# A change to a kernel

A Trainium2 kernel in raw Bass. Each change is traced through the code before it is run; then its result is given, and at the end why.

## The inputs

From the reference program:

~~~python
D_MODEL = 1024
BATCH = 1
SEQ = 256
DEPTH = 1
HEAD_DIM = 64
DIL_PAIRS = ((128, 1), (512, 4), (2048, 16))
DIL_HEADS_PER_GROUP = 4
DIL_HEADS = DIL_HEADS_PER_GROUP * len(DIL_PAIRS)
DIL_WIDTH = DIL_HEADS * HEAD_DIM
DIL_OUT_WIDTH = DIL_HEADS_PER_GROUP * HEAD_DIM
SWA_WINDOW = 128
SWA_Q_HEADS = 8
SWA_KV_HEADS = 2
SWA_Q_WIDTH = SWA_Q_HEADS * HEAD_DIM
SWA_KV_WIDTH = SWA_KV_HEADS * HEAD_DIM
ROPE_THETA = 500000.0
ROPE_DIM = HEAD_DIM // 4
D_FF = 4 * D_MODEL
BLOCK = 128
EPS = 1e-6
NEG = -1e30
IN_SIZES = (DIL_WIDTH, DIL_WIDTH, DIL_WIDTH, SWA_Q_WIDTH, SWA_KV_WIDTH, SWA_KV_WIDTH, D_MODEL, D_MODEL)
IN_WIDTH = sum(IN_SIZES)
DEPTH_2 = 2
MIX_WIDTH = D_MODEL
DIFF_WIDTH = MIX_WIDTH // 2
DIFF_HEADS = DIFF_WIDTH // (2 * HEAD_DIM)
SWA_WIDTH = MIX_WIDTH - DIFF_WIDTH
SWA_Q_HEADS_2 = SWA_WIDTH // HEAD_DIM
SWA_GROUP = SWA_Q_HEADS_2 // SWA_KV_HEADS
WINDOW = 128
D_FF_2 = ((8 * D_MODEL // 3 + 127) // 128) * 128
ROPE_THETA_2 = 10000.0
LN_EPS = 1e-5
def setup_inputs(seed=0):
    out = dict(first_inputs(seed))
    for name, value in second_inputs(seed + 1).items():
        if name != "x":
            out[name + "_2"] = value
    return out
def setup_inputs(seed=0):
    import zlib
    import numpy as np
    out = dict(_drawn_inputs(seed))
    spreads = {}
    factors = {'ln1_g': 8.0,
     'q_norm_a': 8.0,
     'k_norm_a': 8.0,
     'q_norm_b': 8.0,
     'k_norm_b': 8.0,
     'sinks': 64.0,
     'ln2_g': 9.488,
     'diff_lambda_2': 2.891,
     'diff_subln_g_2': 8.0,
     'swa_sink_2': 64.0}
    for name, (base, spread) in spreads.items():
        noise = np.random.default_rng([zlib.crc32(name.encode()), seed]).standard_normal(out[name].shape)
        drawn = base * np.exp(spread * noise) if base else spread * noise
        out[name] = __import__('jax').numpy.asarray(drawn.astype(out[name].dtype))
    for name, factor in factors.items():
        out[name] = (out[name] * factor).astype(out[name].dtype)
    return out
~~~

## The kernel

This version passes the check below. Parts that the changes do not touch are left out, as marked.

~~~python
import math
from contextlib import ExitStack
import numpy as np
import concourse.bass as bass
from concourse import mybir
P = 128
TOK = 256
TT = TOK // P
DM = 1024
KD = DM // P
HD = 64
N1 = 5120
DIL_W = 768
DIL_G, DIL_SLOTS = 3, 4
# ... lines 15 to 27 left out
ROPES = ROPE1 + ROPE2
# ... lines 29 to 34 left out
BW = 512
UB = 4 * BW
# ... lines 37 to 43 left out
DIL_ORDER = (0, 2, 1)
# ... lines 45 to 48 left out
FFN_S = FF2 // FFN_H
# ... lines 50 to 52 left out
U_MLP = U_WOUT1 + 4
U_LAYER = U_MLP + 4 * MLP_S
L_PROJ = 3 * FFN_S
L_WOUT = L_PROJ + P_ALL
L_FFN2 = L_WOUT + 4
L_UNITS = L_FFN2 + 3 * FFN_S
U_ALL = U_LAYER + LAYERS * L_UNITS
# ... lines 60 to 62 left out
QK1_BANKS, QK2_BANKS = 9, 7
HALF = UNITS // 2
# ... lines 65 to 75 left out
ATT_HI = {0: 6, 2: 7, 4: 8, 6: 9, 8: 10, 10: 11, 16: 12, 17: 13, 19: 14}
# ... lines 77 to 79 left out
ATT_ROPES = {0: (P_DQ, 0), 2: (P_DQ, 1), 4: (P_DK, 0), 6: (P_DK, 1)}
# ... lines 81 to 94 left out
FIRST_RING, RING = (0, 1, 2, 3, 4), (2, 3, 5, 6, 0, 1)
SLOT_OF = [FIRST_RING[u % 5] if u < U_MLP else RING[(u - U_MLP) % 6] for u in range(U_ALL)]
def earlier(u):
    return max((v for v in range(u) if SLOT_OF[v] == SLOT_OF[u]), default=None)
def turn_of(u):
    return sum(SLOT_OF[v] == SLOT_OF[u] for v in range(u + 1))
EARLIER = [earlier(u) for u in range(U_ALL)]
TURN = [turn_of(u) for u in range(U_ALL)]
# ... lines 103 to 109 left out
def build(nc, x, positions, ln1_g, w_in, q_norm_a, k_norm_a, q_norm_b, k_norm_b, sinks, w_branch_a,
# ... lines 111 to 127 left out
    with ctx:
# ... lines 129 to 134 left out
        KB = 1024
# ... lines 136 to 145 left out
        raw = [sb(f"raw{j}", [P, UB], at=a) for j, a in enumerate(raw_at)]
        wlo = [sb(f"wlo{j}", [P, UB], F32R, at=a) for j, a in enumerate(raw_at)]
        whi = [sb(f"whi{j}", [P, UB], F32R, at=a) for j, a in enumerate(hi_at)]
# ... lines 149 to 158 left out
        qkt1 = sb("qkt1", [P, QK1_TILES, TOK], at=at_att + 24 * KB)
# ... lines 160 to 200 left out
        part = little("part", [P, TT, ROPES])
# ... lines 202 to 206 left out
        sums = little("sums", [P, TT, 2])
# ... lines 208 to 233 left out
        ps = ctx.enter_context(nc.psum_tensor("ps", [P, 8, BW], F32))
        loaded = [sem(f"loaded{j}") for j in range(len(raw))]
# ... lines 236 to 242 left out
        hi_done = sem("hi_done")
# ... lines 244 to 272 left out
        qk_out = sem("qk_out")
        s_ready = sem("s_ready")
        top_ready = sem("top_ready")
# ... lines 276 to 304 left out
        def load(sp, u, dst, src):
            if EARLIER[u] is not None:
                sp.wait_ge(used, EARLIER[u] + 1)
            sp.dma_start(dst, src).then_inc(loaded[SLOT_OF[u]], 32)
        def rows_of(u, k=4):
            return raw[SLOT_OF[u]][:, :].rearrange("p (k n) -> p k n", k=k)
# ... lines 311 to 313 left out
        def load_rows(sp, u, src):
            load(sp, u, rows_of(u, 2), src)
        def load_columns(sp, u, w, col):
            load(sp, u, rows_of(u, KD), w[:, :, col:col + BW // 2])
        def load_ffn_in(sp, u, w, s):
# ... lines 319 to 322 left out
            for j in range(2):
                if EARLIER[u + j] is not None:
                    sp.wait_ge(used, EARLIER[u + j] + 1)
                for c in range(2):
                    sp.dma_start(rows_of(u + j)[:, :, c * FFN_H:(c + 1) * FFN_H],
                                 w[:, 4 * j:4 * j + 4, c * FF2 + s * FFN_H:c * FF2 + (s + 1) * FFN_H]
                                 ).then_inc(loaded[SLOT_OF[u + j]], 16)
        def load_branch_b(sp, u, j):
            if EARLIER[u] is not None:
                sp.wait_ge(used, EARLIER[u] + 1)
            for r in range(KV):
                sp.dma_start(rows_of(u, 2)[r * HD:(r + 1) * HD, :, :],
                             wb_r[r, :, 2 * j:2 * j + 2, :]).then_inc(loaded[SLOT_OF[u]], 16)
        def load_window_rows(sp, u, l, col):
            if EARLIER[u] is not None:
                sp.wait_ge(used, EARLIER[u] + 1)
            for r in range(KV):
                row = BW + r * 4 * HD
                sp.dma_start(rows_of(u)[r * HD:(r + 1) * HD, :, :],
                             w_out_2[l, row:row + 4 * HD, col:col + BW].rearrange("(g d) n -> d g n", d=HD)
                             ).then_inc(loaded[SLOT_OF[u]], 16)
# ... lines 344 to 362 left out
        def _(sp):
# ... lines 364 to 366 left out
            sp.dma_start(rows_of(0)[:, 2:4, :], w_in_r[:, 2:4, 0:BW]).then_inc(loaded[SLOT_OF[0]], 32)
            sp.dma_start(xres[:, 1, :], x_r[:, 1, :]).then_inc(x_loaded[1], 16)
            sp.dma_start(rows_of(1)[:, 0:2, :], w_in_r[:, 4:6, 0:BW]).then_inc(half_loaded[1], 16)
            sp.dma_start(rows_of(1)[:, 2:4, :], w_in_r[:, 6:8, 0:BW]).then_inc(loaded[SLOT_OF[1]], 32)
# ... lines 371 to 391 left out
            for l in range(LAYERS):
                u, n = U_LAYER + L_UNITS * l, XT1 + 4 * l
                load_ffn(sp, u, 0, l, n)
                load_strip(sp, u + L_PROJ + P_SQ, w_in2_r[l], SQ2)
                load(sp, u + L_PROJ + P_SKV, rows_of(u + L_PROJ + P_SKV, KD), w_in2_r[l][:, :, SK2:SK2 + 2 * KV * HD])
                load_strip(sp, u + L_PROJ + P_DQ, w_in2_r[l], 0)
                load_strip(sp, u + L_PROJ + P_DK, w_in2_r[l], DK2)
                load_strip(sp, u + L_PROJ + P_DV, w_in2_r[l], DV2)
# ... lines 400 to 404 left out
            for t in range(TT):
                for h in range(2):
                    cols = slice(h * BW, (h + 1) * BW)
                    sp.wait_ge(xt_src, 4 * (XT1 + 4 * LAYERS) + 2 * t + h + 1)
                    sp.dma_start(out_r[:, t, cols], xres[:, t, cols]).then_inc(stored, 16)
            sp.wait_ge(stored, 32 * TT)
        def scaled_hi(act, u, blocks):
            j = SLOT_OF[u]
            for b in blocks:
                cols, k = slice(b * BW, (b + 1) * BW), 4 * (u % 2) + b
                m = act.activation(whi[j][:, cols], raw[j][:, cols], ACT.Copy, scale=g_cols[:, k:k + 1])
            return m
        def scaled_lo(dve, u, blocks):
            j = SLOT_OF[u]
            for b in blocks:
                cols, k = slice(b * BW, (b + 1) * BW), 4 * (u % 2) + b
                m = dve.scalar_tensor_tensor(wlo[j][:, cols], raw[j][:, cols], g_cols[:, k:k + 1],
                                             whi[j][:, cols].bitcast(F32), ALU.mult, ALU.subtract)
            return m
        def block_hi(act, k):
            u, b = k // 4, k % 4
            if b == 0:
                act.wait_ge(half_loaded[u], 16)
            elif b == 2:
                act.wait_ge(loaded[SLOT_OF[u]], 32)
            scaled_hi(act, u, (b,)).then_inc(block_rounded if b < 3 else hi_done, 1)
        def wait_block(eng, blocks, units, k):
            u, b = k // 4, k % 4
            if b < 3:
                eng.wait_ge(blocks, 3 * u + b + 1)
            else:
                eng.wait_ge(units, u + 1)
        def block_lo(dve, k):
            u, b = k // 4, k % 4
            wait_block(dve, block_rounded, hi_done, k)
            scaled_lo(dve, u, (b,)).then_inc(block_rest if b < 3 else lo_done, 1)
        def split_hi(act, u):
            j = SLOT_OF[u]
            act.wait_ge(loaded[j], 32 * TURN[u])
            if u < U_BRANCH:
                scaled_hi(act, u, range(4)).then_inc(hi_done, 1)
                return
            act.activation(whi[j][:, :], raw[j][:, :], ACT.Copy).then_inc(hi_done, 1)
        def split_lo(dve, u):
            j = SLOT_OF[u]
            dve.wait_ge(hi_done, u + 1)
            if u < U_BRANCH:
                scaled_lo(dve, u, range(4)).then_inc(lo_done, 1)
                return
            dve.tensor_tensor(wlo[j][:, :], raw[j][:, :], whi[j][:, :].bitcast(F32), ALU.subtract).then_inc(lo_done, 1)
        def split_lo_half(dve, u, h):
            j, part = SLOT_OF[u], slice(h * UB // 2, (h + 1) * UB // 2)
            dve.wait_ge(hi_done, u + 1)
            if u < U_BRANCH:
                m = scaled_lo(dve, u, (2 * h, 2 * h + 1))
            else:
                m = dve.tensor_tensor(wlo[j][:, part], raw[j][:, part], whi[j][:, part].bitcast(F32), ALU.subtract)
            if h == 1:
                m.then_inc(lo_done, 1)
            return m
        def rotate(eng, x1, x2, cos, sin, t1, t2, t3, t4):
            eng.tensor_tensor(t1, x1, cos, ALU.mult)
            eng.tensor_tensor(t2, x2, sin, ALU.mult)
            eng.tensor_tensor(t3, x2, cos, ALU.mult)
            eng.tensor_tensor(t4, x1, sin, ALU.mult)
            eng.drain()
            eng.tensor_tensor(x1, t1, t2, ALU.subtract)
            return eng.tensor_tensor(x2, t3, t4, ALU.add)
        def rsqrt(pool, dst, src, scale, eps, done):
            pool.tensor_scalar(dst, src, scale, eps, ALU.mult, ALU.add)
            pool.drain()
            pool.tensor_tensor(dst, dst, half[:, 0:dst.shape[-1]], ALU.pow).then_inc(done, 1)
        def norm_pool(pool, q):
            for t in range(TT):
                pool.wait_ge(var_ready, 2 * q + t + 1)
                rsqrt(pool, lrs[:, t:t + 1], mv[:, t, 1:2], 1.0 / DM, EPS2 / ALPHA ** 2, lrs_ready)
        def rms_pool(pool, i):
            for t in range(TT):
                pool.wait_ge(rms_sum, 2 * i + t + 1)
                rsqrt(pool, lrs[:, t:t + 1], mv[:, t, 1:2], 1.0 / DM, EPS1, rms_rstd)
        @block.gpsimd
        def _(pool):
            pool.memset(ident[:, :], 0.0)
# ... lines 488 to 544 left out
        def xt_act(act, n, tiles=KD, toks=range(TT), banks=XT_BANKS, halves=range(2)):
            for t in toks:
                for b in halves:
                    m = min(4, tiles - 4 * b)
                    act.wait_ge(xt_tr, 4 * n + 2 * t + b + 1)
                    act.activation(xt_hi[:, 4 * b:4 * b + m, t * P:(t + 1) * P], xt_bank(banks, t, b, m),
                                   ACT.Copy).then_inc(xt_hi_done, 1)
        def paired(ap, heads):
            return ap.rearrange("p (g r d) -> p r g d", r=KV, d=HD)[:, heads // 4]
        def read_strip(act, done, parts, banks, func, scale):
            act.wait_ge(used, done)
            for t in range(TT):
                for col, width, dst in parts:
                    src, d = ps[:, banks[t], col:col + width], dst(t)
                    if len(d.shape) == 3:
                        src = src.rearrange("p (g d) -> p g d", d=HD)
                    m = act.activation(d, src, func, scale=scale[:, t:t + 1])
                m.then_inc(proj_out, 1)
        def read_proj1(act, s):
# ... lines 564 to 569 left out
            elif c < KB1 < c + BW:
                parts = [heads(0, 4), plain(KB1 - c, BW)]
            elif s == 0:
                parts = [plain(0, BW // 2)] + [swapped(BW // 2, i) for i in range(4)]
            elif s == 2:
# ... lines 575 to 579 left out
            read_strip(act, 2 * s + 2, parts, (2 * (s % 2), 2 * (s % 2) + 1), ACT.Copy, lrs)
# ... lines 581 to 593 left out
        def read_qk(act, events):
            for e in events:
                m = min(2, QK1_TILES - 2 * e)
                act.wait_ge(qk_tr, e + 1)
                act.activation(qkt1[:, 2 * e:2 * e + m, :],
                               ps[:, qk_bank(e), 0:m * TOK].rearrange("p (k n) -> p k n", k=m),
                               ACT.Copy).then_inc(qk_out, 1)
        scores1 = ps[:, 2:4, :].rearrange("p b n -> p (b n)")
# ... lines 602 to 605 left out
        def unit1(u):
            return (2 * (u // 4) + u % 2, u // 2 % 2) if u < HALF else ((u - HALF) % 4, (u - HALF) // 4)
        def pair_place(a, u):
            h, t = unit1(u)
            tok = slice(t * P, (t + 1) * P)
# ... lines 611 to 613 left out
        def width_of(u):
            return (DIL_G if u < HALF else KV) * P * (unit1(u)[1] + 1)
        def exps(act, u):
            act.wait_ge(top_ready, u + 1)
# ... lines 618 to 628 left out
            g = unit1(u)[0]
# ... lines 630 to 633 left out
        def read_pt(act, u):
# ... lines 635 to 638 left out
            act.activation(ptb1[u % 2][:, 0:w], turned1(u)[:, 0:w], ACT.Copy).then_inc(pt_out, 1)
        def pair_act(act, u):
            act.wait_ge(o_ready, u + 2)
            dst, src = pair_place(0, u)
            act.activation(dst, src, ACT.Copy).then_inc(pair_hi, 1)
# ... lines 644 to 656 left out
        def layer_exps(act, l, f):
            act.wait_ge(top_ready, UNITS * (l + 1) + f + 1)
            i, e = f % 4, ebuf_of(f)
            for r in range(KV):
                if f < HALF:
                    n, src = TOK + 1, e[:, r, 0:TOK + 1]
                else:
                    n, src = TOK, layer_set(f)[:, r, :]
                m = act.activation(e[:, r, 0:n], src, ACT.Exp, bias=ntop[:, i, r:r + 1], accum_out=den[:, i, r:r + 1])
            m.then_inc(e_ready, 1)
        def layer_read_pt(act, l, f):
            if f < HALF:
                act.wait_ge(pt_ready, UNITS * (l + 1) + f + 1)
                act.activation(ptb2[f % 2][:, :], turned2(f), ACT.Copy).then_inc(pt_out, 1)
            else:
                act.wait_ge(pt_ready, UNITS * (l + 1) + f + 2)
                act.activation(maps[:, f - HALF:f - HALF + 2, :], turned2(f).rearrange("p (f n) -> p f n", n=TOK),
                               ACT.Copy).then_inc(pt_out, 2)
        def out_place(f):
            return ps[:, (7, 3, 7, 6)[(f - HALF) // 2], f % 2 * P:(f % 2 + 1) * P]
        def window_out_act(act, l, f):
            act.wait_ge(o_ready, UNITS * (l + 1) + f + 2)
            act.activation(ot_hi[:, 4 + f // 2, :], ps[:, 7, 0:TOK], ACT.Copy).then_inc(o_act, 2)
# ... lines 680 to 683 left out
        def layer_read_qk(act, l, e, bank, tile, m):
            act.wait_ge(qk_tr, QK1_BANKS + QK2_BANKS * l + e + 1)
            act.activation(qkt2[:, tile:tile + m, :], ps[:, bank, 0:m * TOK].rearrange("p (k n) -> p k n", k=m),
                           ACT.Copy).then_inc(qk_out, 1)
        def read_window_v(act, l, t):
            act.wait_ge(rope_read, 8 * l + 3 + t)
            act.activation(proj2[:, t, SV2:SV2 + KV * HD], ps[:, 6 + t, KV * HD:2 * KV * HD], ACT.Copy).then_inc(v_read, 1)
        def read_diff_v(act, l, u, t):
            if t == 0:
                act.wait_ge(dv_tile, l + 1)
            else:
                act.wait_ge(used, u + L_PROJ + P_ALL)
            act.activation(proj2[:, t, DV2:DV2 + BW], ps[:, t, :], ACT.Copy).then_inc(v_read, 1)
        def heads_act(act, n, t):
            act.wait_ge(xt_tr, 4 * n + 2 * t + 2)
            act.activation(ot_hi[:, 0:4, t * P:(t + 1) * P], ps[:, 2 + t, :].rearrange("p (k n) -> p k n", k=4),
                           ACT.Copy).then_inc(xt_hi_done, 2)
# ... lines 701 to 721 left out
        def ht_act(act, g, ffn):
            k = (FFN_H if ffn else BW) // P
            for t in range(TT):
                act.wait_ge(hid_tr, hid_turns(g) + t + 1)
                act.activation(ht_hi[0][:, 0:k, t * P:(t + 1) * P],
                               ps[:, HID_BANKS[t], 0:k * P].rearrange("p (k n) -> p k n", k=k),
                               ACT.Copy).then_inc(ht_hi_done, 1)
# ... lines 729 to 731 left out
        def ffn_act(act, u, g, f, after):
            for j in range(2):
                split_hi(act, u + ffn_up(1) + j)
            act.activation(scratch[:, :], ident[:, 0:1], ACT.Silu)
            hidden_act(act, g, u + ffn_up(0) + 1, True)
            split_hi(act, u + ffn_down(0))
            ht_act(act, g, True)
            for s in range(1, FFN_S - 1):
                split_hi(act, u + ffn_up(s + 1))
                gate_act(act, g + s)
                split_hi(act, u + ffn_up(s + 1) + 1)
                split_hi(act, u + ffn_down(s))
                act.wait_ge(hid_ready, 2 * (g + s) + 2)
                act.activation(ht_hi[s % 2][:, 0:2, :], hidden2, ACT.Copy).then_inc(ht_hi_done, 2)
            e = FFN_S - 1
            split_hi(act, u + ffn_down(e))
            for v in after:
                split_hi(act, v)
            gate_act(act, g + e)
            for k in range(2):
                act.wait_ge(hid_ready, 2 * (g + e) + k + 1)
                act.activation(ht_hi[e % 2][:, k, :], hidden2[:, k, :], ACT.Copy).then_inc(ht_hi_done, 1)
        @block.scalar
        def _(act):
# ... lines 756 to 768 left out
            act.wait_ge(loaded[SLOT_OF[2]], 32 * TURN[2])
            scaled_hi(act, 2, (0, 1)).then_inc(block_rounded, 1)
            scaled_hi(act, 2, (2, 3)).then_inc(hi_done, 1)
            for s in range(S1_SOLID):
                if s == 1:
                    split_hi(act, 2 * s + 2)
                    read_proj1(act, s - 1)
                elif s > 1:
                    read_proj1(act, s - 1)
                    split_hi(act, 2 * s + 2)
                split_hi(act, 2 * s + 3)
                if s == 0:
                    rms_act(act, 0)
                if s == 3:
                    act.wait_ge(ang_ready, 1)
                    act.activation(sinb[:, :, :], ang[:, :, :], ACT.Sin)
                    act.activation(cosb[:, :, :], part[:, :, :], ACT.Sin).then_inc(trig_ready, 1)
# ... lines 786 to 791 left out
            split_hi(act, 2 * S1_GATES + 4)
# ... lines 793 to 795 left out
            for i in range(UNITS + 3):
# ... lines 797 to 813 left out
                if i in STEP_HI:
                    split_hi(act, STEP_HI[i])
            split_hi(act, U_WOUT1 + 1)
            xt_act(act, 1, toks=(0,))
            split_hi(act, U_WOUT1 + 2)
            xt_act(act, 1, toks=(1,))
            split_hi(act, U_WOUT1 + 3)
            split_hi(act, mlp_up(0))
            rms_act(act, 1, (0,))
            split_hi(act, mlp_up(0) + 1)
# ... lines 824 to 826 left out
            for j in range(2):
                split_hi(act, mlp_up(1) + j)
            hidden_act(act, 0, mlp_up(0) + 1, False)
            split_hi(act, mlp_down(0))
            ht_act(act, 0, False)
            split_hi(act, mlp_down(0) + 1)
            for s in range(1, MLP_S):
                for j in range(2):
                    if s < MLP_S - 1:
                        split_hi(act, mlp_up(s + 1) + j)
                    act.wait_ge(hid_ready, 2 * s + j + 1)
                    act.activation(ht_hi[s % 2][:, 2 * j:2 * j + 2, :], hidden4[:, 2 * j:2 * j + 2, :],
                                   ACT.Copy).then_inc(ht_hi_done, 1)
                for j in range(2):
                    split_hi(act, mlp_down(s) + j)
            for j in range(2):
                split_hi(act, U_LAYER + j)
            xt_act(act, XT1)
            for l in range(LAYERS):
                u, g, n = U_LAYER + L_UNITS * l, MLP_S + 2 * FFN_S * l, XT1 + 4 * l
                ffn_act(act, u, g, 2 * l, (u + L_PROJ, u + L_PROJ + 1))
                norm_act(act, 3 * l, 0)
                xt_act(act, n + 1, toks=(0,))
                norm_act(act, 3 * l, 1)
                split_hi(act, u + L_PROJ + 2)
                xt_act(act, n + 1, toks=(1,))
                for v in (3, 4, 5):
                    split_hi(act, u + L_PROJ + v)
                act.activation(scratch[:, :], ident[:, 0:1], ACT.Exp)
                for e in range(2):
                    layer_read_qk(act, l, e, 2 + e, 8 + 2 * e, 2)
                for t in range(TT):
                    read_window_v(act, l, t)
                layer_read_qk(act, l, 2, 4, 12, 1)
                for i in range(STEPS):
                    if i == VALUES_0:
                        read_diff_v(act, l, u, 0)
                    if i == VALUES_1:
                        read_diff_v(act, l, u, 1)
                    if i == HEADS_0 + 1:
                        heads_act(act, n + 2, 0)
                    if i < HALF and i in ATT_HI:
                        split_hi(act, u + L_PROJ + ATT_HI[i])
                    if i in WINDOW_OUTS:
                        window_out_act(act, l, WINDOW_OUTS[i])
                    for f in PT_READS.get(i, ()):
                        layer_read_pt(act, l, f)
                    if i in DIFF_TURNS:
                        layer_read_pt(act, l, DIFF_TURNS[i])
                    if i in (TURN_DQ, TURN_DK - 1):
                        e = 3 if i == TURN_DQ else 5
                        for j in range(2):
                            layer_read_qk(act, l, e + j, 4 + j, 2 * (e + j - 3), 2)
                    if i < HALF:
                        layer_exps(act, l, i)
                    if i in DIFF_SCORES:
                        for j in range(2):
                            layer_exps(act, l, DIFF_SCORES[i] + j)
                    if i in DIFF_OUTS:
                        for j in range(2):
                            layer_out_act(act, l, DIFF_OUTS[i] + j)
                    if i >= HALF and i in ATT_HI:
                        split_hi(act, u + L_PROJ + ATT_HI[i])
                heads_act(act, n + 2, 1)
                for t in range(TT):
                    norm_act(act, 3 * l + 1, t)
                    xt_act(act, n + 3, toks=(t,), banks=XT_BANKS_MIX)
                last = l == LAYERS - 1
                ffn_act(act, u + L_FFN2, g + FFN_S, 2 * l + 1, () if last else (u + L_UNITS, u + L_UNITS + 1))
                for t in range(TT):
                    norm_act(act, 3 * l + 2, t)
                    if not last:
                        xt_act(act, n + 4, toks=(t,))
        def xt_dve(dve, n, tiles=KD, toks=range(TT), banks=XT_BANKS, halves=range(2)):
            for t in toks:
                for b in halves:
                    m = min(4, tiles - 4 * b)
                    ks, tok = slice(4 * b, 4 * b + m), slice(t * P, (t + 1) * P)
                    dve.wait_ge(xt_hi_done, 4 * n + 2 * t + b + 1)
                    dve.tensor_tensor(xt_lo[:, ks, tok], xt_bank(banks, t, b, m),
                                      xt_hi[:, ks, tok].bitcast(F32), ALU.subtract).then_inc(xt_lo_done, 1)
        def maxima(dve, u):
            if u >= 3:
                dve.wait_ge(pt_ready, u - 2)
            dve.wait_ge(s_ready, u + 1 if u < HALF else u - u % 2 + 2)
            i, e, s = u % 4, ebuf1[u % 3], scores1
            if u < HALF:
                w = width_of(u)
                n = w // DIL_G
                dve.tensor_tensor_reduce(e[:, 0:w].rearrange("p (g n) -> p g n", g=DIL_G),
                                         s[:, 0:DIL_G * TOK].rearrange("p (g n) -> p g n", g=DIL_G)[:, :, 0:n],
                                         mask[:, 0:DIL_G, TOK - n:TOK], SCALE, -3e38, ALU.add, ALU.max, top[:, i, 0:1])
                dve.drain()
                dve.tensor_scalar(ntop[:, i, 0:1], top[:, i, 0:1], -1.0, None, ALU.mult).then_inc(top_ready, 1)
                return
            g, w = unit1(u)[0], width_of(u) // KV
            dve.tensor_scalar(nsink[:, i, :], sink1[:, g:8:4], -1.0, None, ALU.mult)
            for r in range(KV):
                c = r * BW + u % 2 * TOK
                dve.tensor_tensor_reduce(e[:, r * w:(r + 1) * w], s[:, c:c + w], mask[:, 3, TOK - w:TOK],
                                         SCALE, -3e38, ALU.add, ALU.max, top[:, i, r:r + 1])
            dve.drain()
            dve.scalar_tensor_tensor(ntop[:, i, :], top[:, i, :], -1.0, nsink[:, i, :], ALU.mult, ALU.min).then_inc(top_ready, 1)
        def probs(dve, u):
            i, w, e = u % 4, width_of(u), ebuf1[u % 3]
            if u < HALF:
                dve.wait_ge(e_ready, u + 1)
                dve.reciprocal(rden[:, i, 0:1], den[:, i, 0:1])
                dve.drain()
                dve.tensor_scalar(e[:, 0:w], e[:, 0:w], rden[:, i, 0:1], None, ALU.mult).then_inc(p_ready, 1)
                return
            dve.wait_ge(esink_ready, u - HALF + 1)
            dve.tensor_tensor(den[:, i, :], den[:, i, :], esink[:, i, :], ALU.add)
            dve.drain()
            dve.reciprocal(rden[:, i, :], den[:, i, :])
            dve.drain()
            for r in range(KV):
                c = slice(r * w // KV, (r + 1) * w // KV)
                m = dve.tensor_scalar(e[:, c], e[:, c], rden[:, i, r:r + 1], None, ALU.mult)
            m.then_inc(p_ready, 1)
        def pair_dve(dve, u):
            dve.wait_ge(pair_hi, u // 2 + 1)
            dst, src = pair_place(1, u)
            dve.tensor_tensor(dst, src, pair_place(0, u)[0].bitcast(F32), ALU.subtract).then_inc(o_out, 2)
        def rotate_out(dve, l, part, t, bank, ready):
            heads = 2 if part == P_SKV else 8
            col = {P_SQ: SQ2, P_SKV: SK2, P_DQ: 0, P_DK: DK2}[part]
            x = ps[:, bank, 0:heads * HD].rearrange("p (h d) -> p h d", d=HD)
            c, s = (z[:, 0 if part in (P_SQ, P_DQ) else 1, t:t + 1, :].to_broadcast([P, heads, HD]) for z in (cos2, sin2))
            t1, t2 = (rope[:, 2 * j:2 * j + 2, :].rearrange("p j n -> p (j n)")[:, 0:heads * HD] for j in range(2))
            dve.wait_ge(*ready)
# ... lines 958 to 962 left out
            if part == P_SQ:
# ... lines 964 to 972 left out
        def rope_tables2(dve):
            for j, scale in enumerate((SCALE, 1.0)):
                for h in range(2):
                    cols = slice(h * ROPE2, (h + 1) * ROPE2)
# ... lines 977 to 979 left out
        def layer_max(dve, l, f):
# ... lines 981 to 983 left out
            if f < HALF:
                g, t = window_unit(f)
                dve.tensor_copy(e[:, :, TOK:TOK + 1], sink2[:, l, g:8:4].unsqueeze(2))
                dve.wait_ge(s_ready, b + f - f % 2 + 2)
# ... lines 988 to 991 left out
                dve.scalar_tensor_tensor(ntop[:, i, :], top[:, i, :], -1.0, neg_sink2[:, l, g:8:4],
                                         ALU.mult, ALU.min).then_inc(top_ready, 1)
                return
            dve.wait_ge(s_ready, b + f + 1)
            dve.tensor_reduce(ntop[:, i, :], s, AX.X, ALU.max, negate=True).then_inc(top_ready, 1)
# ... lines 997 to 1021 left out
        def heads_dve(dve, n, t):
            tok = slice(t * P, (t + 1) * P)
# ... lines 1024 to 1050 left out
        def rms_dve(dve, i, toks=range(TT)):
            dve.wait_ge(g_loaded, 16)
            for t in toks:
                dve.wait_ge(rms_rstd, 2 * i + t + 1)
                for h in range(2):
                    cols = slice(h * BW, (h + 1) * BW)
# ... lines 1057 to 1064 left out
        def ht_dve(dve, g, ffn):
            k = (FFN_H if ffn else BW) // P
            for t in range(TT):
                tok = slice(t * P, (t + 1) * P)
# ... lines 1069 to 1075 left out
        def ht_rest(dve, g, par, k, n, src, done, by):
            dve.wait_ge(ht_hi_done, 2 * g + done)
            dve.tensor_tensor(ht_lo[par][:, k:k + n, :], src, ht_hi[par][:, k:k + n, :].bitcast(F32),
                              ALU.subtract).then_inc(ht_lo_done, by)
        def ffn_dve(dve, u, g, after):
# ... lines 1081 to 1105 left out
            for k in range(2):
                cols = slice(k * TOK, (k + 1) * TOK)
# ... lines 1108 to 1120 left out
        def norm_dve(dve, q, n, y, u, ffn, last=False):
            def add(t, h):
                xs, src = xres[:, t, h * BW:(h + 1) * BW], ps[:, 4 + 2 * t + h if ffn else 4 * h + t, :]
                if t == h == 1:
                    dve.wait_ge(used, u + 1)
                elif t == 1 and not ffn:
# ... lines 1127 to 1129 left out
                dve.scalar_tensor_tensor(xs, src, (0.5 if ffn else 1.0) / ALPHA, xs, ALU.mult, ALU.add,
# ... lines 1131 to 1138 left out
            def scale(t):
                dve.drain()
                dve.wait_ge(lrs_ready, 2 * q + t + 1)
                for h in range(2):
                    cols = slice(h * BW, (h + 1) * BW)
# ... lines 1144 to 1163 left out
        def angles(dve):
# ... lines 1165 to 1181 left out
            dve.scalar_tensor_tensor(part[:, :, :], ang[:, :, :], -1.0, ang[:, :, :], ALU.mult, ALU.min)
            dve.drain()
            dve.tensor_scalar(part[:, :, :], part[:, :, :], math.pi / 2, None, ALU.add).then_inc(ang_ready, 1)
# ... lines 1185 to 1205 left out
        def _(dve):
# ... lines 1207 to 1222 left out
            dve.wait_ge(hi_done, 3)
# ... lines 1224 to 1244 left out
            for i in range(UNITS + 3):
# ... lines 1246 to 1251 left out
                elif i < UNITS and i % 2 == 0:
# ... lines 1253 to 1286 left out
            def add_branches(t, h, done):
                cols = slice(h * BW, (h + 1) * BW)
# ... lines 1289 to 1322 left out
            for t in range(TT):
                for h in range(2):
                    cols = slice(h * BW, (h + 1) * BW)
# ... lines 1326 to 1332 left out
            for l in range(LAYERS):
                u, g, n, q = U_LAYER + L_UNITS * l, MLP_S + 2 * FFN_S * l, XT1 + 4 * l, 3 * l
                y, last = 4 + 8 * l, l == LAYERS - 1
                ffn_dve(dve, u, g, (u + L_PROJ, u + L_PROJ + 1))
                norm_dve(dve, q, n + 1, y, u + L_PROJ - 1, True)
                split_lo(dve, u + L_PROJ + 2)
                rotate_out(dve, l, P_SQ, 0, 0, (rope_tile, 4 * l + 1))
                split_lo(dve, u + L_PROJ + 3)
                rotate_out(dve, l, P_SQ, 1, 1, (used, u + L_PROJ + P_SKV))
                split_lo(dve, u + L_PROJ + 4)
                rotate_out(dve, l, P_SKV, 0, 6, (rope_tile, 4 * l + 2))
                rotate_out(dve, l, P_SKV, 1, 7, (used, u + L_PROJ + P_DQ))
                split_lo(dve, u + L_PROJ + 5)
                for i in range(STEPS + 2):
                    if i == HEADS_0 + 1:
                        heads_dve(dve, n + 2, 0)
                    if i in ATT_ROPES:
                        part, t = ATT_ROPES[i]
                        rotate_out(dve, l, part, t, t, (rope_tile, 4 * l + (3 if part == P_DQ else 4)) if t == 0 else
                                   (used, u + L_PROJ + part + 2))
# ... lines 1353 to 1360 left out
                    if i == AHEAD:
                        split_lo_half(dve, u + L_PROJ + ATT_LO[i][0], ATT_LO[i][1]).then_inc(ahead_lo, 1)
                    elif i in DIFF_SCORES and i in ATT_LO:
                        split_lo_half(dve, u + L_PROJ + ATT_LO[i][0], ATT_LO[i][1])
# ... lines 1365 to 1373 left out
                    if i in ATT_LO and i != AHEAD and i not in DIFF_SCORES:
                        split_lo_half(dve, u + L_PROJ + ATT_LO[i][0], ATT_LO[i][1])
# ... lines 1376 to 1380 left out
        def block_of(w, u, b, width=BW):
            return w[SLOT_OF[u]][:, b * width:(b + 1) * width]
        def tile_mm(pe, hi, lo, k, u, b, t, bank, start, stop, width=BW):
            o, tok = ps[:, bank, 0:width], slice(t * P, (t + 1) * P)
            pe.matmul(o, hi[:, k, tok], block_of(whi, u, b, width), start=start, stop=False)
            pe.matmul(o, hi[:, k, tok], block_of(wlo, u, b, width), start=False, stop=False)
            return pe.matmul(o, lo[:, k, tok], block_of(whi, u, b, width), start=False, stop=stop)
# ... lines 1388 to 1403 left out
        def xt_half_pe(pe, n, t, b, src, tiles=KD, banks=XT_BANKS):
            if n == t == b == 0:
                pe.wait_ge(x_half_loaded, 16)
            elif n == 0:
# ... lines 1408 to 1410 left out
            for i, k in enumerate(range(4 * b, min(4 * b + 4, tiles))):
                m = pe.transpose(ps[:, banks[2 * t + b], i * P:(i + 1) * P], src[:, t, k * P:(k + 1) * P], ident[:, :])
            m.then_inc(xt_tr, 1)
        def first_tile(pe, n, u, t, bank, before_last=None):
            o, tok = ps[:, bank, :], slice(t * P, (t + 1) * P)
            for k in range(KD):
# ... lines 1417 to 1420 left out
                pe.matmul(o, xt_hi[:, k, tok], block_of(whi, u + k // 4, k % 4), start=k == 0, stop=False)
                pe.matmul(o, xt_hi[:, k, tok], block_of(wlo, u + k // 4, k % 4), start=False, stop=False)
            for k in range(KD):
# ... lines 1424 to 1427 left out
                m = pe.matmul(o, xt_lo[:, k, tok], block_of(whi, u + k // 4, k % 4), start=False, stop=k == KD - 1)
# ... lines 1429 to 1431 left out
        def first_products(pe, what, ks, t):
            o, tok = ps[:, t, :], slice(t * P, (t + 1) * P)
            for k in ks:
# ... lines 1435 to 1438 left out
                if t == 0 and what == "hi hi":
                    wait_block(pe, block_rounded, hi_done, k)
# ... lines 1441 to 1443 left out
                w = wlo if what == "hi lo" else whi
# ... lines 1445 to 1462 left out
                    for t in range(TT):
                        first_products(pe, what, (k,), t)
                for t in range(TT):
                    m = first_products(pe, "hi lo", (k,), t)
            m.then_inc(used, 1)
        def first_strip(pe, n, src, u, turned=1, banks=XT_BANKS, tile=None):
            for b in range(turned, 2):
                xt_half_pe(pe, n, 0, b, src, KD, banks)
            m = first_tile(pe, n, u, 0, 0, lambda: xt_half_pe(pe, n, 1, 0, src, KD, banks))
            if tile is not None:
                m.then_inc(tile, 1)
            xt_half_pe(pe, n, 1, 1, src, KD, banks)
            first_tile(pe, n, u, 1, 1)
        def tiles_strip(pe, u, bank0, late):
            for t in range(TT):
                for k in range(KD):
                    if t == 0 and k % 4 == 0:
                        pe.wait_ge(lo_done, u + k // 4 + 1)
                    if t == 1 and k == KD - 1:
                        late()
                    m = tile_mm(pe, xt_hi, xt_lo, k, u + k // 4, k % 4, t, bank0 + t, k == 0, k == KD - 1)
                    if t == 1 and k % 4 == 3:
                        m.then_inc(used, 1)
                if t == 0:
                    m.then_inc(y_done, 1)
        def qk_pe(pe, e):
            if e == 6:
                pe.wait_ge(roped, 4)
            before = e - 4 if e < 6 else e - 1
            if before >= 0:
                pe.wait_ge(qk_out, before + 1)
            for i in range(min(2, QK1_TILES - 2 * e)):
                for t in range(TT):
                    m = pe.transpose(ps[:, qk_bank(e), (2 * i + t) * P:(2 * i + t + 1) * P],
                                     qk_src1(2 * e + i, t), ident[:, :])
            m.then_inc(qk_tr, 1)
        def qk_src1(tile, t):
            c = tile * P if tile < 12 else QB1 + (tile - 12) * P
            return proj1[:, t, c:c + P]
        def scores(pe, u):
            if u in (0, HALF):
                pe.wait_ge(qk_out, 6 if u == 0 else QK1_BANKS)
            if u >= 1 and (u < HALF or u % 2 == 0):
                pe.wait_ge(top_ready, u)
            s, (h, qt) = scores1, unit1(u)
            n = P * (qt + 1)
            if u < HALF:
                parts = [(h % 2 ^ (g == 1), 2 * g + h // 2, 6 + 2 * g + h // 2) for g in range(DIL_G)]
            else:
                parts = [(r, 12 + h, 16) for r in range(KV)]
            for i, (r, qtile, ktile) in enumerate(parts):
                rows = slice(r * HD, (r + 1) * HD)
                c = DIL_ORDER.index(i) * TOK if u < HALF else i * BW + u % 2 * TOK
                m = pe.matmul(s[:, c:c + n], qkt1[rows, qtile, qt * P:(qt + 1) * P], qkt1[rows, ktile, 0:n],
                              start=True, stop=True)
            m.then_inc(s_ready, 1)
        def turn_probs(pe, u):
            pe.wait_ge(p_ready, u + 1)
            if u >= 1:
                pe.wait_ge(pt_out, u if u <= HALF else u - 1)
            for j in range(width_of(u) // P):
                m = pe.transpose(turned1(u)[:, j * P:(j + 1) * P], ebuf1[u % 3][:, j * P:(j + 1) * P], ident[:, :])
            m.then_inc(pt_ready, 1)
        def pair_outputs(pe, u):
            pe.wait_ge(pt_out, u + 2)
            pe.wait_ge(o_out, u)
            nk = unit1(u)[1] + 1
            if u < HALF:
                terms = [(g, k) for g in range(DIL_G) for k in range(nk)]
                for i, (g, k) in enumerate(terms):
                    j = DIL_ORDER.index(g) * nk + k
                    for r in range(2):
                        h = unit1(u + r)[0]
                        m = pe.matmul(ps[r * HD:(r + 1) * HD, 6, 0:P], proj1[:, k, V1 + (4 * g + h) * HD:V1 + (4 * g + h + 1) * HD],
                                      ptb1[(u + r) % 2][:, j * P:(j + 1) * P], start=i == 0, stop=i == len(terms) - 1)
            else:
                for j in range(2):
                    for k in range(nk):
                        for r in range(KV):
                            c = (r * nk + k) * P
                            m = pe.matmul(ps[r * HD:(r + 1) * HD, 6, j * P:(j + 1) * P], proj1[:, k, VB1 + r * HD:VB1 + (r + 1) * HD],
                                          ptb1[(u + j) % 2][:, c:c + P], start=k == 0, stop=k == nk - 1)
            m.then_inc(o_ready, 2)
        def gate_piece(pe, p):
            s, t, k = S1_SOLID + p // (2 * KD), p // KD % 2, p % KD
            if k == 0:
                pe.wait_ge(proj_out, 2 * s - 1 + t)
            if t == 0 and k % 4 == 0:
                pe.wait_ge(lo_done, 2 * s + k // 4 + 1)
            m = tile_mm(pe, xt_hi, xt_lo, k, 2 * s + k // 4, k % 4, t, t, k == 0, k == KD - 1)
            if t == 1 and k % 4 == 3:
                m.then_inc(used, 1)
            if t == 0 and k == KD - 1:
                m.then_inc(gate_tile, 1)
        def branch_a_piece(pe, p):
            t, h, k = p // 4, p // 2 % 2, p % 2
# ... lines 1559 to 1562 left out
            if p == 4:
                pe.wait_ge(top_ready, UNITS)
# ... lines 1565 to 1567 left out
        def layer_turn_qk(pe, l, what, tile, tiles, col, heads):
            pe.wait_ge(roped, 4 + 8 * l + heads)
            if what == "dq":
                pe.wait_ge(qk_out, QK1_BANKS + QK2_BANKS * l + 3)
                pe.wait_ge(pt_out, UNITS * (l + 1) + 1)
            elif what == "dk":
                pe.wait_ge(qk_out, QK1_BANKS + QK2_BANKS * l + 5)
# ... lines 1575 to 1582 left out
        def layer_scores(pe, l, f):
            b, qk = UNITS * (l + 1), QK1_BANKS + QK2_BANKS * l
            if f == 0:
                pe.wait_ge(qk_out, qk + 3)
            elif f <= HALF:
                if f % 2 == 0:
                    pe.wait_ge(top_ready, b + f)
            elif f == HALF + 1:
# ... lines 1591 to 1593 left out
            if f == HALF:
                pe.wait_ge(qk_out, qk + 7)
# ... lines 1596 to 1601 left out
            for r in range(KV):
                rows = slice(r * HD, (r + 1) * HD)
                m = pe.matmul(layer_set(f)[:, r, :], qkt2[rows, q, t * P:(t + 1) * P], qkt2[rows, k, :],
                              start=True, stop=True)
            m.then_inc(s_ready, 1)
        def layer_turn_probs(pe, l, f):
# ... lines 1608 to 1610 left out
            elif f >= 2:
                pe.wait_ge(pt_out, UNITS * (l + 1) + (f - 1 if f < HALF else f))
            if f == 2:
                pe.wait_ge(qk_out, QK1_BANKS + QK2_BANKS * l + 5)
            if f == 6:
                pe.wait_ge(qk_out, QK1_BANKS + QK2_BANKS * l + 7)
# ... lines 1617 to 1629 left out
        def layer_outputs(pe, l, f):
# ... lines 1631 to 1633 left out
            elif f % 2 == 0:
                if f == HALF + 2:
                    pe.wait_ge(e_ready, UNITS * (l + 2) - 1)
                elif f == HALF + 6:
# ... lines 1638 to 1654 left out
        def strip_piece(pe, l, u, p):
            part = p // 16
            t, k = (p % 16) // 8, p % 8
            if part == 3:
                wout_piece(pe, l, u + L_WOUT + t, t, 4, k // 4, k % 4, True)
                return
            v = u + L_PROJ + (P_DQ, P_DK, P_DV)[part]
            if k == 0:
                pe.wait_ge(rope_read, 8 * l + (1, 5, 7)[part] + t)
            if part == 2 and t == 0 and k == 4:
                pe.wait_ge(ahead_lo, l + 1)
            elif t == 0 and k % 4 == 0:
                pe.wait_ge(lo_done, v + k // 4 + 1)
            if part == 2 and t == 0 and k == 6:
# ... lines 1669 to 1672 left out
            if t == 0 and k == KD - 1:
                m.then_inc(dv_tile if part == 2 else rope_tile, 1)
# ... lines 1675 to 1698 left out
        def up_unit(pe, u, j, tiles):
            o, w = lambda k: ps[:, UP_BANKS[j] + k, :], SLOT_OF[u]
            block = lambda b, k: slice(b * BW // 2 + k * P, b * BW // 2 + (k + 1) * P)
            pe.wait_ge(hi_done, u + 1)
            for k in tiles:
                for b in range(KD):
                    pe.matmul(o(k).rearrange("p (j n) -> p j n", j=2), whi[w][:, block(b, k)], xt_both[:, :, b, :],
# ... lines 1706 to 1711 left out
        def up_chunk(pe, u, g, first=None, tile=False):
            for j in range(2):
# ... lines 1714 to 1716 left out
                elif up_index(g) > 0:
# ... lines 1718 to 1755 left out
                for h in range(2):
                    for k in range(2):
                        if t == h == k == 1 and late is not None:
                            late()
                        m = down_tile(pe, end, k, h, t, False, k == 1, k, par)
                    m.then_inc(used if t == h == 1 else y_done, 1)
        @block.tensor
        def _(pe):
            def turn_idly(times):
                for _ in range(times):
                    pe.transpose(ps[:, 3, 0:P], ident[:, :], ident[:, :])
            pe.wait_ge(ident_ready, 1)
            turn_idly(12)
            xt_half_pe(pe, 0, 0, 0, xres)
            pe.wait_ge(g_rows_loaded, 16)
            pe.transpose(ps[:, 0, 0:KD], g_rows[:, :], ident[0:KD, 0:KD]).then_inc(g_turned, 1)
            xt_half_pe(pe, 0, 0, 1, xres)
            turn_idly(4)
            pe.wait_ge(xt_hi_done, 1)
            turn_idly(2)
            pe.wait_ge(half_loaded[0], 16)
            turn_idly(4)
            first_projection(pe)
            strip(pe, 2, pair(1))
            for s in range(2, S1_GATES + 1):
                pe.wait_ge(proj_out, 2 * s - 2)
                strip(pe, 2 * s, pair(s % 2))
            pe.wait_ge(roped, 2)
            p = 0
            for e in range(6):
                qk_pe(pe, e)
                if e >= 3:
                    for _ in range(QK1_FILL):
                        gate_piece(pe, p)
                        p += 1
            pe.wait_ge(proj_out, 2 * S1_GATES)
            for i in range(UNITS + 3):
                n_fill = GATE_FILL[i] if i < UNITS else BRANCH_FILL[i]
                piece = gate_piece if i < UNITS else branch_a_piece
                if i == UNITS:
                    p = 0
                if i < HALF:
                    scores(pe, i)
                elif i < UNITS and i % 2 == 0:
                    scores(pe, i)
                    scores(pe, i + 1)
                if i >= 4 and i % 2 == 0:
                    pair_outputs(pe, i - 4)
                if 2 <= i < HALF + 2:
                    turn_probs(pe, i - 2)
                elif HALF + 2 <= i <= UNITS and i % 2 == 0:
                    turn_probs(pe, i - 2)
                    turn_probs(pe, i - 1)
                if TURN_QB <= i < TURN_QB + 3:
                    qk_pe(pe, 6 + i - TURN_QB)
                for _ in range(n_fill):
                    piece(pe, p)
                    p += 1
            for t in range(TT):
                pe.wait_ge(o_out, HALF + 4 * (t + 1))
                for j in range(2):
                    u = U_BRANCH + 1 + j
                    if t == 0:
                        pe.wait_ge(lo_done, u + 1)
                    for k in range(2):
                        for h in range(2):
                            m = tile_mm(pe, ob_hi, ob_lo, 2 * j + k, u, 2 * k + h, t, 4 + 2 * t + h,
                                        j == k == 0, j == k == 1)
                    if t == 1:
                        m.then_inc(used, 1)
                    if t == 1 and j == 0:
                        for b in range(2):
                            xt_half_pe(pe, 1, 0, b, mixed)
                if t == 0:
                    m.then_inc(branch_tile0, 1)
            first_strip(pe, 1, mixed, U_WOUT1, 2)
            tiles_strip(pe, U_WOUT1 + 2, 2, lambda: xt_half_pe(pe, 2, 0, 0, normed))
            first_strip(pe, 2, normed, mlp_up(0))
            for s in range(1, MLP_S):
                up_chunk(pe, mlp_up(s), s, False if s == 1 else None)
                down(pe, (mlp_down(s - 1), mlp_down(s - 1) + 1), s - 1, 1 - s % 2, s == 1)
            e = MLP_S - 1
            for j in range(2):
# ... lines 1839 to 1850 left out
            for l in range(LAYERS):
                u, g, n = U_LAYER + L_UNITS * l, MLP_S + 2 * FFN_S * l, XT1 + 4 * l
                ffn_pe(pe, u, g, 2 * l, n, lambda: xt_half_pe(pe, n + 1, 0, 0, xres))
                first_strip(pe, n + 1, xres, u + L_PROJ, tile=rope_tile)
                v = u + L_PROJ + P_SKV
# ... lines 1856 to 1929 left out
~~~

## The check

Each version is built for the chip and then run in the instruction-level simulator with its race detector on. The run must end, and the outputs must be finite and agree with the reference within bounds. A version can fail by a data race, a semaphore race, a deadlock, NaN or inf, wrong values, a read of memory that it has not written, or a refusal by the build. The simulator fills memory that was never written with NaN and refuses most reads of bytes that still belong to an earlier tile.

## Change 1, to the kernel above

~~~diff
--- before.py
+++ after.py
@@ -908,13 +908,16 @@
         def maxima(dve, u):
             if u >= 3:
                 dve.wait_ge(pt_ready, u - 2)
-            dve.wait_ge(s_ready, u + 1 if u < HALF else u - u % 2 + 2)
+            dve.wait_ge(s_ready, u + 1 if u < HALF and unit1(u)[1] == 1 else u - u % 2 + 2)
             i, e, s = u % 4, ebuf1[u % 3], scores1
             if u < HALF:
                 w = width_of(u)
                 n = w // DIL_G
-                dve.tensor_tensor_reduce(e[:, 0:w].rearrange("p (g n) -> p g n", g=DIL_G),
-                                         s[:, 0:DIL_G * TOK].rearrange("p (g n) -> p g n", g=DIL_G)[:, :, 0:n],
+                if unit1(u)[1] == 0:
+                    src = s[:, u % 2 * BW:u % 2 * BW + w].rearrange("p (g n) -> p g n", g=DIL_G)
+                else:
+                    src = s[:, 0:DIL_G * TOK].rearrange("p (g n) -> p g n", g=DIL_G)[:, :, 0:n]
+                dve.tensor_tensor_reduce(e[:, 0:w].rearrange("p (g n) -> p g n", g=DIL_G), src,
                                          mask[:, 0:DIL_G, TOK - n:TOK], SCALE, -3e38, ALU.add, ALU.max, top[:, i, 0:1])
                 dve.drain()
                 dve.tensor_scalar(ntop[:, i, 0:1], top[:, i, 0:1], -1.0, None, ALU.mult).then_inc(top_ready, 1)
@@ -1500,9 +1503,9 @@
             c = tile * P if tile < 12 else QB1 + (tile - 12) * P
             return proj1[:, t, c:c + P]
         def scores(pe, u):
-            if u in (0, HALF):
-                pe.wait_ge(qk_out, 6 if u == 0 else QK1_BANKS)
-            if u >= 1 and (u < HALF or u % 2 == 0):
+            if u == HALF:
+                pe.wait_ge(qk_out, QK1_BANKS)
+            if u < HALF or u % 2 == 0:
                 pe.wait_ge(top_ready, u)
             s, (h, qt) = scores1, unit1(u)
             n = P * (qt + 1)
@@ -1516,6 +1519,18 @@
                 m = pe.matmul(s[:, c:c + n], qkt1[rows, qtile, qt * P:(qt + 1) * P], qkt1[rows, ktile, 0:n],
                               start=True, stop=True)
             m.then_inc(s_ready, 1)
+        def first_scores(pe, u):
+            if u == 0:
+                pe.wait_ge(qk_out, 6)
+            else:
+                pe.wait_ge(top_ready, u)
+            for g, j in ((0, 0), (0, 1), (2, 0), (2, 1), (1, 1), (1, 0)):
+                h = unit1(u + j)[0]
+                r, c = h % 2 ^ (g == 1), j * BW + DIL_ORDER.index(g) * P
+                rows = slice(r * HD, (r + 1) * HD)
+                m = pe.matmul(scores1[:, c:c + P], qkt1[rows, 2 * g + h // 2, 0:P], qkt1[rows, 6 + 2 * g + h // 2, 0:P],
+                              start=True, stop=True)
+            m.then_inc(s_ready, 2)
         def turn_probs(pe, u):
             pe.wait_ge(p_ready, u + 1)
             if u >= 1:
@@ -1794,7 +1809,10 @@
                 piece = gate_piece if i < UNITS else branch_a_piece
                 if i == UNITS:
                     p = 0
-                if i < HALF:
+                if i < HALF and unit1(i)[1] == 0:
+                    if i % 2 == 0:
+                        first_scores(pe, i)
+                elif i < HALF:
                     scores(pe, i)
                 elif i < UNITS and i % 2 == 0:
                     scores(pe, i)
~~~

### Trace

1. The diff, hunk by hunk.
- Hunk 1, `maxima`: the `s_ready` wait becomes `u - u % 2 + 2` for dilated units with token tile 0; their source becomes `s[:, u % 2 * BW:u % 2 * BW + w]`, PSUM bank 2 or 3.
- Hunk 2, `scores`: the `qk_out >= 6` wait at u == 0 goes; the `u >= 1` guard on `top_ready` goes.
- Hunk 3: new `first_scores`, six matmuls into `scores1` (banks 2 and 3) from `qkt1`, `s_ready` += 2.
- Hunk 4, TensorE loop: for i < HALF with tile 0, even i calls `first_scores`, odd i issues no scores.

2. Unit numbering. UNITS is defined in lines left out. `unit1` gives 4 heads by 2 tiles for the dilated half and 4 by 2 for the window half, so HALF = 8, UNITS = 16. `unit1(u) = (2 * (u // 4) + u % 2, u // 2 % 2)`: u0 (0,0), u1 (1,0), u2 (0,1), u3 (1,1), u4 (2,0), u5 (3,0), u6 (2,1), u7 (3,1). `first_scores` runs at i = 0 and 4; `scores` at 2, 3, 6, 7 and from 8.

3. Does `s_ready` keep its count? After i0: 2; i2: 3; i3: 4; i4: 6; i6: 7; i7: 8; i8: 9, 10. `maxima` waits: u0 and u1 for 2, u2 for 3, u3 for 4, u4 and u5 for 6, u6 for 7, u7 for 8, u8 for 10. Each value is reached exactly and none is jumped over; the skipped values 1 and 5 have no printed waiter. The total at the end of the half is unchanged, so `layer_max` values `b + f + 1` hold.

4. Removed waits. `scores(0)` is no longer called, and `first_scores(0)` carries `pe.wait_ge(qk_out, 6)`. That also covers ScalarE's `read_qk` reads of the transposing banks for events 0 to 5. `top_ready >= 0` is never issued, since `scores` starts at u = 2.

5. Is `scores1` overwritten while VectorE reads it? `scores(2)` waits `top_ready >= 2`, raised after `maxima(1)`; the reduce is followed by `dve.drain()` before the incrementing instruction. `first_scores(4)` waits 4, after `maxima(3)`. `scores(6)` waits 6, after `maxima(5)`. `scores(8)` waits 8. During `maxima(0)` and `maxima(1)` TensorE issues nothing into banks 2 and 3 in the printed lines: `gate_piece` uses banks 0 and 1, `pair_outputs` bank 6. `turned1` and `qk_bank` are left out; their timing relative to `top_ready` is not altered, except that unit 1's scores now lie in bank 3 from i0, a period in which unit 0's third group occupied bank 3 before too.

6. Deadlock? `maxima(1)` needs 2, given at i0. `maxima(4)` needs `pt_ready >= 2` and `s_ready >= 6`; `turn_probs(1)` is issued at i3, before `first_scores(4)`. `maxima(5)` needs `pt_ready >= 3`, from `turn_probs(2)` at i4 after `first_scores(4)`, as in the old order. Every TensorE wait left is one of the old waits, with those at i1 and i5 dropped, and every `s_ready` value arrives at the same step or earlier, except u0 and u4, served by the same step. No cycle is added.

7. Layout and values. `DIL_ORDER.index(g)`: g0 → 0, g2 → 1, g1 → 2. Columns c = j·512 + {0, 128, 256}, width 128: bank 2 columns 0 to 383 for j = 0, bank 3 likewise for j = 1. `maxima` reads w = 3·128 = 384 columns from `u % 2 * BW`, viewed as [3, 128], in the same slot order as the old `s[:, 0:768]` view, so `mask[:, 0:3, 128:256]` still matches. All six blocks are written before the read. Operands equal the old `parts`: row half `h % 2 ^ (g == 1)`, q tile `2 * g + h // 2`, k tile `6 + 2 * g + h // 2`, tokens 0:128. Each matmul has `start=True, stop=True`; a later start clears written-bits but leaves data, and nothing accumulates.

8. Row tiles. `rows = slice(r * HD, (r + 1) * HD)` puts the operands at partition 0 or 64, two different row tiles; the outputs span all 128 partitions. For u = 0 (h = j), and equally u = 4 (h = 2 + j):
- m1 (g0, j0): r 0, bank 2, column 0
- m2 (g0, j1): r 1, bank 3, column 0
- m3 (g2, j0): r 0, bank 2, column 128
- m4 (g2, j1): r 1, bank 3, column 128
- m5 (g1, j1): r = 1 ^ 1 = 0, bank 3, column 256
- m6 (g1, j0): r = 0 ^ 1 = 1, bank 2, column 256

9. How the old code placed them. In `scores`, g0 and g2 share r = h % 2 and land at columns 0 and 256 (bank 2); g1 has the other r and lands at 512 (bank 3). The window half uses `i * BW`, bank 2 for r 0 and bank 3 for r 1. So `DIL_ORDER` gave each row tile its own bank within a unit. The new packing puts all three groups of a unit into one bank, and g1 always has the opposite r.

10. Do two row tiles write one bank unordered? m4 (row tile 64, bank 3) is followed at once by m5 (row tile 0, bank 3), with no wait or drain between them. The Trainium skill, "TensorE: Matmul & The Clock Gate", states that matmuls start and end in program order but that those on distinct row groups run concurrently, starting about 4 ns apart. So order of completion does not keep m4 and m5 apart in time. The Trainium skill, "PSUM — Partial Sum Buffer", states that different row tiles may not access one bank together, that software must synchronise them, and that such writes, of one tiling mode, into one bank and quadrant raise the collision error at four or more fp32 columns. Here each writes 128 columns over all four quadrants. Disjoint columns do not help. The question stays open and becomes a bank conflict.

11. Bank 2 shows the same pattern: m3 (r 0) and m6 (r 1) share it. m5 sits on m3's row tile and may separate them in practice, but no semaphore does. The only increment is on m6, and the only wait precedes m1.

12. Across calls. `scores(2)` after `first_scores(0)` waits `top_ready >= 2`, which follows `s_ready >= 2` and so the completion of m6; row tiles of successive dilated calls are ordered through VectorE.

13. Weighing. Counts, waits, layout and values close in steps 3 to 7 and 12. The fault met first is in step 10: m4 and m5 of `first_scores(0)`, adjacent, different row tiles, bank 3, met on every schedule at i = 0 of the first attention. No printed line refuses the build, the operands having the shapes of the old ones. The forecast is a PSUM bank conflict reported as a data race.

Verdict before the run: it fails with a data race (chance of passing: 14 in 100).

### Result

The version failed with a data race.

~~~text
PsumBankConflict: PSUM bank conflict (core 0): PE WRITE(ps) and the earlier PE WRITE(ps) both use PSUM bank 3, partitions 0-31, and nothing orders them: the earlier instruction is PE instruction #412 and engine PE is only synchronized with PE instructions through #405. PSUM collision: two Tensor Engine matmuls from different row tiles (stationary operands at SBUF partitions 64 and 0, tiling mode 64x128) write the same PSUM bank quadrant (partitions 0-127 and 0-127) without ordering. The PE array runs different row tiles of one tiling mode concurrently; on trn2 this is NRT error 1004 (PSUM_COLLISION) at 4 or more fp32 columns per matmul and silently wrong sums at 1-2 columns.
Prior Instruction I-4776 :  PE Matmult out=[dt.float32@ps_set+1664:[[4096, 128], [1, 128]]] in=[dt.float32@qkt1_81_set+281088:[[4352, 64], [1, 128]], dt.float32@qkt1_81_set+279552:[[4352, 64], [1, 128]]] start_tensor_calc=True stop_tensor_calc=True tile_size=(64, 128) tile_position=(64, 0) 
Current Instruction I-4777 :  PE Matmult out=[dt.float32@ps_set+1792:[[4096, 128], [1, 128]]] in=[dt.float32@qkt1_81_set+2048:[[4352, 64], [1, 128]], dt.float32@qkt1_81_set+512:[[4352, 64], [1, 128]]] start_tensor_calc=True stop_tensor_calc=True tile_size=(64, 128) tile_position=(0, 0) 
~~~

## Trying a fix

Step 10 found it: I-4776 (position 64, element offset 1664) is m4 and I-4777 (position 0, offset 1792) is m5, both in bank 3. A repair that keeps the packing must order m4 before m5 and step 11's m3 before m6; one wait on m4's completion, before m5, serves both.

~~~diff
--- before.py
+++ after.py
@@ -1531,5 +1531,8 @@
                 m = pe.matmul(scores1[:, c:c + P], qkt1[rows, 2 * g + h // 2, 0:P], qkt1[rows, 6 + 2 * g + h // 2, 0:P],
                               start=True, stop=True)
-            m.then_inc(s_ready, 2)
+                if (g, j) == (2, 1):
+                    m.then_inc(s_ready, 1)
+                    pe.wait_ge(s_ready, u + 1)
+            m.then_inc(s_ready, 1)
         def turn_probs(pe, u):
             pe.wait_ge(p_ready, u + 1)
~~~

The wait for u + 1, 1 or 5, passes only once m4 is complete, and m3 completes before it in program order. m5 and m6 then use different banks. The total stays 2 per call, and both maxima still wait for u - u % 2 + 2, so neither can start early. The final increment follows the wait, so no semaphore race is expected. The remaining risk is a fault behind this one in left-out bank choices, such as turned1 or qk_bank; it is small. Chance of passing: 88 in 100.

The patched version passed the check.

The run confirms that the wait after m4 ends the conflict and that counts, layout and values hold; the patched version was not run on a chip. The packing stays. Given up is the overlap of m5 and m6 with m3 and m4. The wait serves both bank pairs, so the run does not test the bank 2 pair alone. The doubt over `turned1` and `qk_bank` was a guess at left-out lines.

## Why change 1 failed

The rule comes from the message and the Trainium skill, "PSUM — Partial Sum Buffer": different row tiles of one tiling mode may not write one bank quadrant unordered. At 128 columns a chip raises error 1004, so it is harmed too. Before the change, `DIL_ORDER.index(i) * TOK` kept a unit's two row tiles in separate banks, and `pe.wait_ge(top_ready, u)` ordered successive dilated units, whose row tiles can swap.

The trace in hindsight. Step 10 decided it, on the table of step 8. The pass of the patched version bears out the values of step 7 and the counts of step 3, with one of the two increments moved to m4. The bank 2 pair of step 11 never got a report of its own: the first run stopped at m5, and the patched version orders both pairs. Step 2 inferred HALF = 8 and UNITS = 16 with `UNITS` left out, and steps 4 and 5 rested partly on the left-out `qk_bank` and `turned1`.

To carry over. When a change repacks the PSUM outputs of matmuls whose operands start at different partitions (here 0 and 64), list row tile, tiling mode, bank and output quadrants (32 partitions each) for each matmul, and check that no quadrant of a bank is written from two row tiles of one tiling mode without a wait on the earlier write's completion or an explicit drain between them; disjoint columns and program order do not suffice.
